# A change to a kernel

A Trainium2 kernel in Tile. Each change is traced through the code before it is run; then its result is given, and at the end why.

## The inputs

From the reference program:

~~~python
D_MODEL = 1024
BATCH = 1
SEQ = 512
DEPTH = 2
HEAD_DIM = 64
N_HEADS_A = D_MODEL // HEAD_DIM
WIDTH_A = N_HEADS_A * HEAD_DIM
N_Q_HEADS_B = D_MODEL // HEAD_DIM
N_KV_HEADS_B = 4
GROUP_B = N_Q_HEADS_B // N_KV_HEADS_B
WIDTH_B = N_Q_HEADS_B * HEAD_DIM
KV_WIDTH_B = N_KV_HEADS_B * HEAD_DIM
WINDOW = 128
Q_BLOCK = 128
ROT_DIM = HEAD_DIM // 4
ROPE_THETA = 500000.0
EPS = 1e-6
N_A_LAYERS = DEPTH // 2
N_B_LAYERS = DEPTH - N_A_LAYERS
DEPTH_2 = 1
D_MIX = D_MODEL
HG_HEADS = 4
HG_DK = 128
HG_DV = 128
HG_WIDTH = HG_HEADS * HG_DV
HG_CHUNK = 64
SA_HEADS = 4
SA_HEAD_DIM = 64
SA_WIDTH = SA_HEADS * SA_HEAD_DIM
IDX_HEADS = 8
IDX_DIM = 32
IDX_TOPK_MAX = 256
IDX_TOPK_DIV = 4
CV_WIDTH = D_MIX - HG_WIDTH - SA_WIDTH
CV_WIDTH_FILTER = 31
D_FF = 4 * D_MODEL
N_MOD = 6
NEG_BIG = -1e30
TINY = 1e-30
D_IN = sum(IN_SIZES)
_drawn_inputs = setup_inputs
def setup_inputs(seed=0):
    out = dict(first_inputs(seed))
    for name, value in second_inputs(seed + 1).items():
        if name != "x":
            out[name + "_2"] = value
    return out
def setup_inputs(seed=0):
    import zlib
    import numpy as np
    out = dict(_drawn_inputs(seed))
    spreads = {}
    factors = {'norm_a_g': 7.429,
     'b_forget': 4.405,
     'qnorm_a_g': 8.0,
     'knorm_a_g': 8.0,
     'kv_norm_g': 8.0,
     'knorm_b_g': 8.0,
     'norm_b_g': 8.0,
     'qnorm_b_g': 8.0,
     'sinks': 64.0,
     'norm_mix_w_2': 31.368,
     'hg_onorm_w_2': 64.0,
     'cv_b_2': 200.0,
     'cv_ln_w_2': 200.0,
     'cv_ln_b_2': 200.0,
     'ada_b_2': 7.212,
     'norm_mlp_w_2': 8.0,
     'cv_w_2': 12.502,
     'mlp_w1_2': 7.846,
     'mlp_w2_2': 7.245}
    for name, (base, spread) in spreads.items():
        noise = np.random.default_rng([zlib.crc32(name.encode()), seed]).standard_normal(out[name].shape)
        drawn = base * np.exp(spread * noise) if base else spread * noise
        out[name] = __import__('jax').numpy.asarray(drawn.astype(out[name].dtype))
    for name, factor in factors.items():
        out[name] = (out[name] * factor).astype(out[name].dtype)
    return out
~~~

## The kernel

This version passes the check below. Parts that the changes do not touch are left out, as marked.

~~~python
from contextlib import ExitStack
import numpy as np
import concourse.bass as bass
import concourse.tile as tile
from concourse import mybir
from concourse._compat import with_exitstack
F32 = mybir.dt.float32
F32R = mybir.dt.float32r
BF16 = mybir.dt.bfloat16
U8 = mybir.dt.uint8
I32 = mybir.dt.int32
AF = mybir.ActivationFunctionType
ALU = mybir.AluOpType
AX = mybir.AxisListType
PSUM = bass.MemoryType.PSUM
DRAM = bass.MemoryType.DRAM
EPS = 1e-6
BIG = 1e30
NEG_BIG = -1e30
TINY = 1e-30
MAGIC = 12582912.0
COLS = {}
_n = 0
for _name, _w in (("kvg", 8), ("nbg", 8), ("qga", 1), ("kga", 1), ("bf", 1), ("qgb", 1), ("kgb", 1),
                  ("cvw", 62), ("cvb", 2), ("lnw", 2), ("lnb", 2), ("lbl", 4), ("adab", 48)):
    COLS[_name] = (_n, _w)
    _n += _w
NCOLS = _n
ROWS = {}
_n = 0
for _name, _w in (("nag", 1024), ("c", 1024), ("nmix", 1024), ("nmlp", 1024), ("fin", 1024),
                  ("onorm", 512), ("sink", 16), ("ropeg", 64), ("freq", 8)):
    ROWS[_name] = (_n, _w)
    _n += _w
NROWS = _n
CONST = {}
_n = 0
for _name, _w in (("ident", 128), ("causal", 128), ("band", 256), ("lev", 384)):
    CONST[_name] = (_n, _w)
    _n += _w
NCONST = _n
def _two_pi_parts():
    rest, parts = 2 * np.pi, []
    for _ in range(4):
        e = np.floor(np.log2(rest))
        c = np.floor(rest / 2.0 ** (e - 11)) * 2.0 ** (e - 11)
        parts.append(float(c))
        rest -= c
    return parts
@with_exitstack
def decoder_kernel(ctx: ExitStack, tc: tile.TileContext, a: dict, out: bass.AP, upto="all"):
    nc = tc.nc
    te, ve, ac, gp, sy = nc.tensor, nc.vector, nc.scalar, nc.gpsimd, nc.sync
    const = ctx.enter_context(tc.tile_pool(name="const", bufs=1))
    s8 = ctx.enter_context(tc.tile_pool(name="s8", bufs=10))
    wpool = ctx.enter_context(tc.tile_pool(name="wpool", bufs=1))
    work = ctx.enter_context(tc.tile_pool(name="work", bufs=1))
    small = ctx.enter_context(tc.tile_pool(name="small", bufs=1))
    psum = ctx.enter_context(tc.tile_pool(name="psum", bufs=1, space=PSUM))
    dram = ctx.enter_context(tc.tile_pool(name="dram", bufs=1, space=DRAM))
    def S8(shape, dt, name):
        return s8.tile(shape, dt, name=name, tag="s8")
    def W2(name, shape=(128, 512), dt=F32, tag="w2"):
        return work.tile(list(shape), dt, name=name, tag=tag, bufs={"w2": 7, "pt": 2}[tag])
    def S4(shape, name, dt=F32):
        return work.tile(list(shape), dt, name=name, tag="s4", bufs=7)
    def U4(name):
        return S4([128, 1024], name)
    def after(i, dep):
        tc.add_manual_dep(i.ins, dep.ins.name, mybir.DependencyInfo(mybir.DependencyClass.NoSync,
                          mybir.DependencyReason.DATA), reason="not before it is needed")
    def R4(name):
        return work.tile([128, 1024], F32, name=name, tag="r4", bufs=3)
    def SM(w, name):
        return small.tile([128, w], F32, name=name, tag=f"sm{w}", bufs=12 if w <= 8 else 6)
    def PM(name, shape=(128, 512), tag="mm"):
        return psum.tile(list(shape), F32, name=name, tag=tag, bufs={"mm": 3, "ss": 2, "tt": 2, "oo": 1}[tag])
    vlast = [None]
    def note(eng, i):
        if eng is ve:
            vlast[0] = i
        return i
    def ts(eng, o, i, s1, op0, s2=None, op1=None, **kw):
        if op1 is None:
            return note(eng, eng.tensor_scalar(o, i, s1, None, op0=op0, **kw))
        return note(eng, eng.tensor_scalar(o, i, s1, s2, op0=op0, op1=op1, **kw))
    def tt(eng, o, x, y, op):
        return note(eng, eng.tensor_tensor(o, x, y, op=op))
    def stt(o, x, s, y, op0, op1, **kw):
        return note(ve, ve.scalar_tensor_tensor(o, x, s, y, op0=op0, op1=op1, **kw))
    xs = [U4("xx") for _ in range(4)]
    sy.dma_start(xs[0], a["x"][0])
    cst = const.tile([128, 512], F32, name="cst")
    ident = cst[:, 0:128]
    causal = cst[:, 128:256]
    band = cst[:, 256:512]
    cols = const.tile([128, NCOLS], F32, name="cols")
    sy.dma_start(ident, a["const"][:, 0:128])
    def col(name, j=0, n=1):
        o = COLS[name][0]
        return cols[:, o + j:o + j + n]
    def row_dma(dst, name, j=0, n=None, eng=None):
        o, w = ROWS[name]
        n = w if n is None else n
        src = a["rows"][0:1, o + j:o + j + n]
        return (eng or ac).dma_start(dst, src.to_broadcast([128, n]))
    nag = R4("nag")
    wq0 = [wpool.tile([128, 2, 512], F32, name="raw", tag="raw", bufs=3) for _ in range(3)]
    row_dma(nag, "nag", eng=sy)
    for q in range(3):
        sy.dma_start(wq0[q], a["wa"][0][:, 2 * q:2 * q + 2, :])
        if q > 0:
            sy.dma_start(xs[q], a["x"][q])
    sy.dma_start(xs[3], a["x"][3])
    sy.dma_start(cols, a["cols"])
    sy.dma_start(cst[:, 128:512], a["const"][:, 128:512])
    rsm = const.tile([128, 88], F32, name="rsm")
    row_dma(rsm, "sink", 0, 88, eng=sy)
    pos_i = const.tile([128, 4], I32, name="pos_i")
    sy.dma_start(pos_i, a["pos"])
    def late_consts(dep):
        for c in ("qga", "qgb"):
            o = COLS[c][0]
            after(ts(ve, cols[:, o:o + 1], cols[:, o:o + 1], -0.125, ALU.mult), dep)
        after(ve.tensor_copy(identb, ident), dep)
        after(ve.tensor_copy(causb, causal), dep)
    identb = const.tile([128, 128], BF16, name="identb")
    causb = const.tile([128, 128], BF16, name="causb")
    mhalf = const.tile([128, 16], F32, name="mhalf")
    gp.memset(mhalf, -0.5)
    ones1 = const.tile([128, 1], F32, name="ones1")
    gp.memset(ones1, 1.0)
    warm = const.tile([128, 1], F32, name="warm")
    ac.activation(warm, ones1, AF.Square)
    qsc = const.tile([128, 1], F32, name="qsc")
    gp.memset(qsc, -0.125)
    klow = [const.tile([128, 4, 512], F32R, name=f"klow{i}") for i in range(2)]
    for t in klow:
        gp.memset(t[64:128, 0:4:2].bitcast(F32), 0.0)
        gp.memset(t[0:64, 1:4:2].bitcast(F32), 0.0)
    def rstd(ss, w, n, name, f=1.0):
        m = SM(w, name + "m")
        ts(ve, m, ss, f / n, ALU.mult, f * EPS, ALU.add)
        r = SM(w, name + "r")
        tt(gp, r, m, mhalf[:, 0:w], ALU.pow)
        return r
    ropes = {}
    def rope_tables():
        pf = SM(4, "pf")
        after(ve.tensor_copy(pf, pos_i), lastn)
        ang = SM(32, "ang")
        tt(ve, ang.rearrange("p (t j) -> p t j", j=8), pf[:, :, None].to_broadcast([128, 4, 8]),
           rsm[:, None, 80:88].to_broadcast([128, 4, 8]), ALU.mult)
        n = SM(32, "n")
        ts(ve, n, ang, 1.0 / (2 * np.pi), ALU.mult, MAGIC, ALU.add)
        ts(ve, n, n, MAGIC, ALU.subtract)
        nh = SM(32, "nh")
        ts(ve, nh, n, 1.0 / 2048, ALU.mult, MAGIC, ALU.add)
        ts(ve, nh, nh, MAGIC, ALU.subtract, 2048.0, ALU.mult)
        nl = SM(32, "nl")
        tt(ve, nl, n, nh, ALU.subtract)
        r = ang
        for c in _two_pi_parts():
            for part in (nh, nl):
                r2 = SM(32, "rr")
                stt(r2, part, -c, r, ALU.mult, ALU.add)
                r = r2
        lim = 3.1415925
        rs = SM(32, "rs")
        ts(ve, rs, r, lim, ALU.min, -lim, ALU.max)
        rc = SM(32, "rc")
        ts(ve, rc, r, float(np.pi / 2), ALU.add)
        m = SM(32, "mm_")
        ts(ve, m, rc, float(np.pi), ALU.is_gt)
        rc2 = SM(32, "rc2")
        stt(rc2, m, float(-2 * np.pi), rc, ALU.mult, ALU.add)
        rc3 = SM(32, "rc3")
        ts(ve, rc3, rc2, lim, ALU.min, -lim, ALU.max)
        sn = SM(32, "sn")
        ac.activation(sn, rs, AF.Sin)
        cs = SM(32, "cs")
        ac.activation(cs, rc3, AF.Sin)
        sn3 = sn.rearrange("p (t j) -> p t j", j=8)
        cs3 = cs.rearrange("p (t j) -> p t j", j=8)
        for w, nm in ((0, "q"), (1, "k")):
            g1 = rsm[:, None, 16 + 32 * w:24 + 32 * w].to_broadcast([128, 4, 8])
            g2 = rsm[:, None, 24 + 32 * w:32 + 32 * w].to_broadcast([128, 4, 8])
            tab = const.tile([128, 4, 2, 2, 8], F32, name="rope" + nm)
            tt(ve, tab[:, :, 0, 0], cs3, g1, ALU.mult)
            tt(ve, tab[:, :, 0, 1], sn3, g1, ALU.mult)
            tt(ve, tab[:, :, 1, 1], cs3, g2, ALU.mult)
            stt(tab[:, :, 1, 0], sn3, -1.0, g2, ALU.mult, ALU.mult)
            ropes[nm] = tab
    gpa = ()
    spare = {"set": None, "n": 0}
    def split_tiles(c):
        spare["n"] += 1
        if spare["set"] is not None and c == 512 and spare["n"] % 5 == 0:
            t = klow[spare["set"]]
            return t[:, 0:2], t[:, 2:4]
        return [wpool.tile([128, 2, c], F32R, name=n, tag=n, bufs=4) for n in ("wh", "wl")]
    def load_group(src, c=512, g=None, gpl=None, pre=(), deps=()):
        res = []
        for half in range(2):
            for q in range(2):
                if len(res) < len(pre):
                    r = pre[len(res)]
                else:
                    r = wpool.tile([128, 2, c], F32, name="raw", tag="raw", bufs=3)
                    sy.dma_start(r, src[:, 4 * half + 2 * q:4 * half + 2 * q + 2, :])
                wh, wl = split_tiles(c)
                if g is None:
                    i = ac.activation(wh, r, AF.Copy), tt(gp if len(res) in (gpa if gpl is None else gpl) else ve, wl, r, wh.bitcast(F32), ALU.subtract)
                    for x, d in zip(i, deps[len(res)] if len(res) < len(deps) else ()):
                        after(x, d)
                else:
                    for k in range(2):
# ... lines 218 to 222 left out
    def mm3(o, pairs):
        n = len(pairs)
        for i, ((lh, ll), (rh, rl)) in enumerate(pairs):
            te.matmul(o, lh, rh, start=i == 0, stop=False)
            te.matmul(o, lh, rl, start=False, stop=False)
            te.matmul(o, ll, rh, start=False, stop=i == n - 1)
    def gemm_t(xt, w, tb, o, ks=range(8), c0=0):
        xh, xl = xt
        n = o.shape[-1]
        mm3(o, [((xh[k // 4][:, k % 4, tb * 128:tb * 128 + 128], xl[k // 4][:, k % 4, tb * 128:tb * 128 + 128]),
                 (w[k // 2][0][:, k % 2, c0:c0 + n], w[k // 2][1][:, k % 2, c0:c0 + n])) for k in ks])
    def gemm_w(xt, w, c0, m, o, half=None):
        xh, xl = xt
        t = slice(0, 512) if half is None else slice(half * 256, half * 256 + 256)
        mm3(o, [((w[k // 2][0][:, k % 2, c0:c0 + m], w[k // 2][1][:, k % 2, c0:c0 + m]),
                 (xh[k // 4][:, k % 4, t], xl[k // 4][:, k % 4, t])) for k in range(8)])
    def new_xt(name):
        return ([S8([128, 4, 512], F32R, name + f"h{i}") for i in range(2)],
                [S8([128, 4, 512], F32R, name + f"l{i}") for i in range(2)])
    def split_ps(xh, xl, ps):
        return ac.activation(xh, ps, AF.Copy), tt(ve, xl, ps, xh.bitcast(F32), ALU.subtract)
    def to_xt(xt, u, tb, shift=None):
        t = slice(tb * 128, tb * 128 + 128)
        for q in range(2):
            pt = PM("pt", (128, 4, 128), "tt")
            xh, xl = xt[0][q][:, :, t], xt[1][q][:, :, t]
            for k in range(4):
                te.transpose(pt[:, k], u[:, (4 * q + k) * 128:(4 * q + k + 1) * 128], ident)
            if shift is None:
                i = split_ps(xh, xl, pt)
# ... lines 253 to 259 left out
    def norm_r(h, u, name):
        ss = SM(1, name + "s")
        last["sq"] = ac.activation(u, h, AF.Square, accum_out=ss)
        return rstd(ss, 1, 1024, name)
    mod = const.tile([128, 48], F32, name="mod")
    ada = {"j": 0, "c": None}
    ADEP = int("1")
    def ada_step(n=1):
        if ada["j"] < 48 and ada["c"] is None:
            crow = U4("crow")
            row_dma(crow, "c")
            cact = R4("cact")
            ac.activation(cact, crow, AF.Tanh, scale=0.5)
            stt(cact, cact, 1.0, crow, ALU.add, ALU.mult)
            ts(ve, cact, cact, 0.5, ALU.mult)
            ada["c"] = cact
        for j in range(ada["j"], min(48, ada["j"] + n)):
            w = R4("adaw")
            sy.dma_start(w, a["ada"][j])
            i = ve.tensor_tensor_reduce(w, w, ada["c"], 1.0, 0.0, op0=ALU.mult, op1=ALU.add, accum_out=mod[:, j:j + 1])
            if ADEP and vlast[0] is not None:
                after(i, vlast[0])
            ada["j"] = j + 1
    hd = {}
    for nm in ("a", "b", "c"):
        hd[nm] = dram.tile([128, 4, 1024], F32, name="hd" + nm)
    cd = dram.tile([16, 512], F32, name="cd")
    xta = new_xt("xa")
    for tb in range(4):
# ... lines 289 to 291 left out
        if tb > 0:
            after(last["sq"], sp[0])
        lastn = stt(u, xx, r, nag, ALU.mult, ALU.mult)
        sp = to_xt(xta, u, tb)
# ... lines 296 to 299 left out
    KD = "g"
    def flush(keep=0):
        for g in list(pending):
            if next(g, None) is None:
                pending.remove(g)
        while len(pending) > keep:
            for g in list(pending):
                if next(g, None) is None:
                    pending.remove(g)
# ... lines 309 to 317 left out
        def scaled():
            res = []
            for q in range(nh // 4):
                t = W2("qd", (128, 4, 64))
                tt(ve, t, ps[:, q * 256:q * 256 + 256].rearrange("p (h d) -> p h d", d=64),
                   r[:, 4 * q:4 * q + 4, None].to_broadcast([128, 4, 64]), ALU.mult)
                res.append(t)
            return res
        return scaled
    def rope(q4, tab):
        U = W2("ropeu", (128, 4, 2, 8))
        V = W2("ropev", (128, 4, 2, 8))
        for x0, t, o in ((0, 0, U), (8, 1, V)):
            tt(gp, o, q4[:, :, None, x0:x0 + 8].to_broadcast([128, 4, 2, 8]),
               tab[:, None, t].to_broadcast([128, 4, 2, 8]), ALU.mult)
        tt(gp, q4[:, :, 0:16], U.rearrange("p h a b -> p h (a b)"), V.rearrange("p h a b -> p h (a b)"), ALU.add)
    def forget():
        wr = W2("wfr", (128, 8, 16))
        ac.dma_start(wr, a["wf"])
        wh = W2("wfh", (128, 8, 16), F32R)
# ... lines 338 to 344 left out
        pt = PM("ptz", (128, 64), "tt")
        for tb in range(4):
            te.transpose(pt[:, tb * 16:(tb + 1) * 16], zr[0:16, tb * 128:(tb + 1) * 128], ident[0:16, 0:16])
        fc = W2("fc", (128, 6, 64))
        z, u, d, s_, t, p = (fc[:, n] for n in range(6))
# ... lines 350 to 362 left out
        pt = PM("ptf", (128, 512), "tt")
        for tb in range(4):
            te.transpose(pt[0:16, tb * 128:(tb + 1) * 128], z[:, tb * 16:(tb + 1) * 16], ident)
        cc = W2("cc")
        ve.tensor_tensor_scan(cc[0:16], ones1[0:16].to_broadcast([16, 512]), pt[0:16], 0.0, op0=ALU.mult,
# ... lines 368 to 383 left out
    def pair_t(ts_, parts, tb):
        pt = PM("pt", (128, 4, 128), "tt")
        for q, t in enumerate(ts_):
            for p in range(2):
                te.transpose(pt[:, 2 * q + p], t[:, 2 * p:2 * p + 2].rearrange("p a b -> p (a b)"), ident)
        for q, (g, hi, lo) in enumerate(parts):
            stack(pt[:, 2 * q:2 * q + 2], g, hi, lo, tb)
    def qk_group(xt, w, parts, tab=None, off=None):
        n = 4 * len(parts)
        for tb in range(4):
# ... lines 394 to 399 left out
            def finish(tb=tb, scaled=scaled):
                qd = scaled()
                for t in qd:
                    if tab is not None:
                        rope(t, tab[:, tb])
                yield 1
                pair_t(qd, parts, tb)
                yield None
            pending.append(finish())
            yield
    def qk_mm(o, q, kh, kl, qs, ks, stop):
        te.matmul(o, q[:, qs], kh[:, ks], start=True, stop=False)
        te.matmul(o, q[:, qs], kl[:, ks], start=False, stop=stop)
    def pair_qk(Q, KH, KL, pl):
        def qk(S, s, i, stop):
            n, h = max(256, 128 * (i + 1)), 2 * pl + s
            qk_mm(S[:, :n], Q[:, h], KH[:, h], KL[:, h], slice(i * 128, i * 128 + 128), slice(0, n), stop)
        return qk
    def run(g):
        for _ in g:
            pass
    def v_group(xt, w, dst, c=512):
        for tb in range(4):
            ps = PM("psv")
            gemm_t(xt, w, tb, ps[:, :c])
            flush(2)
            ac.activation(dst[:, tb], ps[:, :c], AF.Copy)
            yield
    def prob(S, pos_row, n, init, nm, l, name):
        Sp = W2("Sp")
        ve.tensor_tensor_reduce(Sp[:, :n], S, pos_row, 1.0, init, op0=ALU.add, op1=ALU.min, accum_out=nm)
        P = W2("P")
        ac.activation(P[:, :n], Sp[:, :n], AF.Exp, bias=nm, scale=-1.0, accum_out=l)
        return P
    def normalise(P, l):
        rl = SM(1, "rl")
        ve.reciprocal(rl, l)
        gp.tensor_scalar(P, P, rl, 1.0, op0=ALU.mult, op1=ALU.mult)
    cnt = [0, int("5")]
    def evac(o, i):
        cnt[0] += 1
        if cnt[0] % cnt[1]:
            ac.activation(o, i, AF.Copy)
        else:
            ve.tensor_copy(o, i)
    def fox_pair(qk, v, p, pos_of, O):
        for i in range(4):
            n = 128 * (i + 1)
            PT = []
            for s in range(2):
                S = PM("S", tag="ss")
                pos_row, tri = pos_of(s, i)
                qk(S, s, i, not tri)
                if tri:
                    te.matmul(S[:, n - 128:n], identb, causb, start=False, stop=True)
                nm, l = SM(1, "nm"), SM(1, "l")
                P = prob(S[:, :n], pos_row, n, 3e38, nm, l, "fx")
                normalise(P[:, :n], l)
                pt = PM("ptp", (128, 4, 128), "tt")
                for j in range(i + 1):
                    te.transpose(pt[:, j], P[:, j * 128:(j + 1) * 128], ident)
                T = W2("PT", (128, 4, 128), tag="pt")
                evac(T[:, :i + 1], pt[:, :i + 1])
                PT.append(T)
            for j in range(i + 1):
                for s in range(2):
                    te.matmul(O[64 * s:64 * s + 64, i * 128:(i + 1) * 128],
                              v[:, j, (2 * p + s) * 64:(2 * p + s + 1) * 64], PT[s][:, j],
                              start=j == 0, stop=j == i)
            yield
    def gate_unit(xt, w, c0):
        ps = PM("psg")
        gemm_w(xt, w, c0, 128, ps)
        t = W2("tg")
        ac.activation(t, ps, AF.Tanh, scale=0.5)
        y = W2("yg")
        return y, ve.scalar_tensor_tensor(y, t, 1.0, ps, op0=ALU.add, op1=ALU.mult)
    def finish_og(xt, k, o_ap, y):
        og = W2("og")
        stt(og, o_ap, 0.5, y, ALU.mult, ALU.mult)
        xh, xl = xt[0][k // 4][:, k % 4], xt[1][k // 4][:, k % 4]
        gp.tensor_scalar(xh, og, 1.0, 0.0, op0=ALU.mult, op1=ALU.add)
        tt(ve, xl, og, xh.bitcast(F32), ALU.subtract)
    xto = ([None, None], [None, None])
    osb = {}
    def gates(xt, wsrc, half, og, o_of, g=None):
        wg = load_group(wsrc, g=g)
        og[0][half] = S8([128, 4, 512], F32R, "ogh")
        og[1][half] = S8([128, 4, 512], F32R, "ogl")
        for m in range(4):
            y, last = gate_unit(xt, wg, 128 * m)
            finish_og(og, 4 * half + m, o_of(m), y)
        return last
    qkt, vt = {}, {}
    def a_qk(r):
        Q, KH = S8([128, 4, 512], F32R, "Q"), S8([128, 4, 512], F32R, "KH")
        KL = klow[r % 2]
        qkt[r] = Q, KH, KL
        yield from qk_group(xta, wq0 if r == 0 else load_group(a["wa"][r]), ((col("qga"), Q, None), (col("kga"), KH, KL)))
    def a_v(half):
        vt[half] = S8([128, 4, 512], F32, "v")
        yield from v_group(xta, load_group(a["wa"][4 + half]), vt[half])
    def a_fox(p):
        r, pl, half = p // 2, p % 2, p // 4
        Q, KH, KL = qkt[r]
        ck = S4([128, 2, 512], "ck")
        for s in range(2):
            ac.dma_start(ck[:, s], cd[2 * p + s:2 * p + s + 1, :].to_broadcast([128, 512]))
        O = PM("O", tag="oo")
        yield from fox_pair(pair_qk(Q, KH, KL, pl), vt[half], p % 4, lambda s, i: (ck[:, s, :128 * (i + 1)], True), O)
        if pl == 0:
            osb[p // 2] = S4([128, 2, 512], "osb")
        ac.activation(osb[p // 2][:, pl], O, AF.Copy)
        yield
    G = {}
    for w in "q0 q0 q0 q0 v0 v0 R F v0 v0 p0 p0 p0 p0 p0 q1 q1 d2 q1 q1 p1 q2 d2 q2 d2 p1 p1 q2 q2 v1 p1 p2 p2 p2 p2 p3 v1 p3 p3 d2 p1 p3 d2 d2 v1 v1 d2 p4 q3 p2 q3 p3 d2 q3 p4 p4 q3 p4 p5 d2 p5 d2 p5 p5 p4 p6 p6 p6 p6 g0 p6 p7 p7 p7 p7 p5 p7 d2 g1 d2".split():
        n = int(w[1]) if len(w) > 1 else 0
        if w == "F":
# ... lines 518 to 529 left out
        elif w[0] == "g":
            flush()
            lastg = gates(xta, a["wa"][6 + n], n, xto, lambda m, n=n: osb[2 * n + m // 2][:, m % 2])
        else:
            g = G.get(w[:2]) or G.setdefault(w[:2], (a_qk if w[0] == "q" else a_v)(n))
            for _ in range(4 if len(w) == 3 and w[2] == "*" else 1 if len(w) == 2 else int(w[2])):
                next(g, None)
    def residual(xt, wname, src, dst, late, gcast=None, then=None, ks=range(8), gpl=()):
        hs = [S8([128, 2, 1024], F32, "hres") for _ in range(2)]
        for i in range(2):
            for j in range(2):
                after(sy.dma_start(hs[i][:, j], src(2 * i + j)), late)
        for cg in range(2):
            w = load_group(a[wname][cg], gpl=gpl)
            for tb in range(4):
                ps = PM("pso")
                gemm_t(xt, w, tb, ps, ks)
                hv = hs[tb // 2][:, tb % 2, cg * 512:(cg + 1) * 512]
                if gcast is None:
                    tt(ve, hv, ps, hv, ALU.add)
                else:
                    t = W2("gm")
                    tt(ve, t, ps, gcast[:, cg * 512:(cg + 1) * 512], ALU.mult)
                    tt(gp if RPO == 'g' else ve, hv, t, hv, ALU.add)
                if cg == 1:
                    if dst is not None:
                        ac.dma_start(dst[:, tb], hs[tb // 2][:, tb % 2])
                    then(tb, hs[tb // 2][:, tb % 2])
    xtb = new_xt("xb")
    def after_a(tb, h):
        if upto == "A":
            sy.dma_start(out[tb], h)
            return
        u = U4("ub")
        r = norm_r(h, u, "nb")
        ts(ve, u, h, r, ALU.mult)
        to_xt(xtb, u, tb)
    residual(xto, "woa", lambda tb: a["x"][tb], hd["a"], lastg, then=after_a)
    if upto == "A":
        return
    KHb = S8([128, 4, 512], F32R, "KHb")
    KLb = klow[0]
    spare["set"] = 1
    vb = S8([128, 4, 512], F32, "vb")[:, :, 0:256]
    nsink = const.tile([128, 16], F32, name="nsink")
    after(ts(ve, nsink, rsm[:, 0:16], -1.0, ALU.mult), lastg)
    nbg = col("nbg", 0, 8)
    xto = ([None, None], [None, None])
    OT, Qm = {}, {}
    cnt[1] = int("1000")
    def b_kv(_):
        yield from qk_group(xtb, load_group(a["wkv"], g=col("kvg", 0, 8)), ((col("kgb"), KHb, KLb),), ropes["k"], vb)
    def b_q(m):
        Qm[m] = [S8([128, 4, 512], F32R, "Qb") for _ in range(2)]
        yield from qk_group(xtb, load_group(a["wb"][m], g=nbg), tuple((col("qgb"), q, None) for q in Qm[m]),
                            ropes["q"])
    def b_attn(m, n):
        Qs = Qm[m]
        if (m, 0) not in OT:
            for i in range(2):
                OT[m, i] = S4([128, 2, 512], "OT")
        k0, nk = (0, 128) if n == 0 else ((n - 1) * 128, 256)
        nm, l = SM(8, "nm8"), SM(8, "l8")
        Ps = [S4([128, 4, 256], "Pb") for _ in range(2)]
        for s in range(2):
            for i2 in range(2):
                S = PM("S", (128, 2, 256), tag="ss")
                for ii in range(2):
                    i = 2 * i2 + ii
                    qk_mm(S[:, ii], Qs[i // 2][:, 2 * (i % 2) + s], KHb[:, 2 * m + s], KLb[:, 2 * m + s],
                          slice(n * 128, n * 128 + 128), slice(k0, k0 + 256), True)
                for ii in range(2):
                    i = 2 * i2 + ii
                    j = s * 4 + i
                    Sp = W2("Spb")
                    ve.tensor_tensor_reduce(Sp[:, :nk], S[:, ii, :nk], band[:, 256 - nk:256], 1.0,
                                            nsink[:, m * 8 + j:m * 8 + j + 1], op0=ALU.add, op1=ALU.min,
                                            accum_out=nm[:, j:j + 1])
                    ac.activation(Ps[s][:, i, :nk], Sp[:, :nk], AF.Exp, bias=nm[:, j:j + 1], scale=-1.0,
                                  accum_out=l[:, j:j + 1])
            yield
        e = SM(8, "e8")
        tt(ve, e, nm, rsm[:, m * 8:m * 8 + 8], ALU.add)
        ac.activation(e, e, AF.Exp)
        rl = SM(8, "rl8")
        tt(ve, rl, l, e, ALU.add)
        ve.reciprocal(rl, rl)
        O = PM("Ob", (128, 4, 128), tag="oo")
        nkb = nk // 128
        PTs = {}
        for s in range(2):
            for i in range(4):
                j = s * 4 + i
                gp.tensor_scalar(Ps[s][:, i, :nk], Ps[s][:, i, :nk], rl[:, j:j + 1], 1.0, op0=ALU.mult, op1=ALU.mult)
            for kb in range(nkb):
                pt = PM("ptp", (128, 4, 128), "tt")
                for i in range(4):
                    te.transpose(pt[:, i], Ps[s][:, i, kb * 128:kb * 128 + 128], ident)
                T = W2("PT", (128, 4, 128), tag="pt")
                evac(T, pt)
                PTs[s, kb] = T
            yield
        for kb in range(nkb):
            for s in range(2):
                g = 2 * m + s
                te.matmul(O[64 * s:64 * s + 64], vb[:, n - nkb + 1 + kb, g * 64:g * 64 + 64],
                          PTs[s, kb], start=kb == 0, stop=kb == nkb - 1)
        for i in range(2):
            evac(OT[m, i][:, :, n * 128:(n + 1) * 128], O[:, 2 * i:2 * i + 2])
        yield
    G = {}
    for w in "k0 k0 k0 k0 q0 q0 q0 x01 x01 x01 q0 q1 d2 x01 x01 x02 x03 x02 x03 x03 x03 x03 x02 x00 q1 d2 x02 x00 d2 q1 d2 x02 d2 q1 x00 x11 x10 x11 d2 x00 x00 g0 x11 x13 x11 x13 x12 x11 x12 d2 x12 x12 x10 x13 x12 d2 x13 x10 x10 x13 x10 g1".split():
        n = int(w[1])
        if w[0] == "d":
            ada_step(n)
        elif w[0] == "x":
            if w not in G:
                flush()
                G[w] = b_attn(n, int(w[2]))
            next(G[w], None)
        elif w[0] == "g":
            flush()
            lastg = gates(xtb, a["wb"][2 + n], n, xto, lambda i, n=n: OT[n, i // 2][:, i % 2], g=nbg)
        else:
            g = G.get(w[:2]) or G.setdefault(w[:2], (b_q if w[0] == "q" else b_kv)(n))
            for _ in range(4 if len(w) == 3 and w[2] == "*" else 1 if len(w) == 2 else int(w[2])):
                next(g, None)
    ada_step(max(0, int("40") - ada["j"]))
    ada["c"] = None
    def mod_col(part):
        c = mod[:, part * 8:part * 8 + 8]
        tt(ve, c, c, col("adab", part * 8, 8), ALU.add)
        return c
    def mod_row(part, name, w=None):
        r = R4(name)
        if w is not None:
            row_dma(r, w)
        mod_col(part)
        for q in range(2):
            pt = PM("ptm", (128, 4, 128), "tt")
            for k in range(4):
                j = part * 8 + 4 * q + k
                te.transpose(pt[:, k], mod[:, j:j + 1].to_broadcast([128, 128]), ident)
            o = r[:, q * 512:(q + 1) * 512]
            if w is None:
                ac.activation(o, pt.rearrange("p a b -> p (a b)"), AF.Copy)
            else:
                stt(o, pt.rearrange("p a b -> p (a b)"), 1.0, o, ALU.add, ALU.mult)
        return r
    A1 = mod_row(1, "A1", "nmix")
    sh1 = mod_col(0)
    xtc = new_xt("xc")
    def after_b(tb, h):
        if upto == "B":
            sy.dma_start(out[tb], h)
            return
        u = U4("uc")
        r = norm_r(h, u, "nc")
        stt(u, h, r, A1, ALU.mult, ALU.mult)
        to_xt(xtc, u, tb, sh1)
    residual(xto, "wob", lambda tb: hd["a"][:, tb], hd["b"], lastg, then=after_b)
    if upto == "B":
        return
    levf = W2("levf")[:, 0:384]
    sy.dma_start(levf, a["const"][:, 512:896])
    idc = const.tile([128, 64], F32, name="idc")
    tt(ve, idc, ident[:, 0:64], ident[:, 64:128], ALU.add)
    levm = const.tile([128, 6, 64], U8, name="levm")
    ve.tensor_copy(levm, levf.rearrange("p (l j) -> p l j", j=64))
    gpc = [int(x) for x in "0123"]
    gpo = [int(x) for x in "0"]
    cnt[1] = int("1000")
    LAG = "v"
    SELP = "p"
    RPO = "v"
    bigc = const.tile([128, 1], F32, name="bigc")
    gp.memset(bigc, BIG)
    st = {}
    glu_t = {}
    pos_m = {}
    def score(tb):
        n = 128 * (tb + 1)
        sct = work.tile([128, 2, 512], F32, name="sct", tag="r4", bufs=3)
        sc, cur = sct[:, 0], sct[:, 1]
        for h in range(8):
            S = PM("Si", tag="ss")
# ... lines 716 to 727 left out
    def select(tb, sct):
        if not pos_m:
            posm = S4([128, 1152], "posm", BF16)
            pos_m.update({1: posm[:, 0:256], 2: posm[:, 256:640], 3: posm[:, 640:1152]})
        n = 128 * (tb + 1)
        sc, cur = sct[:, 0], sct[:, 1]
# ... lines 734 to 750 left out
        if "p" in SELP:
            ac.activation(pos_m[tb], gt[:, :n], AF.Identity, scale=-BIG, bias=bigc)
        else:
            ts(ve, pos_m[tb], gt[:, :n], -BIG, ALU.mult, BIG, ALU.add)
    lbt = SM(4, "lbt")
    lbl = col("lbl", 0, 4)
    after(tt(ve, lbt, lbl, lbl, ALU.subtract), lastg)
    ac.activation(lbt, lbt, AF.Exp)
    lbr = SM(4, "lbr")
    ve.reciprocal(lbr, lbt)
    tt(ve, lbt, lbt, lbr, ALU.mult)
    lb = const.tile([128, 4], F32, name="lb")
    tt(ve, lb, lbt, lbt, ALU.subtract)
    oml = const.tile([128, 4], F32, name="oml")
    ts(ve, oml, lb, -1.0, ALU.mult, 1.0, ALU.add)
    xtm = ([None, None], [None, None])
    def mix_out(q, k, o, f=1.0):
        for part in xtm:
            if part[q] is None:
                part[q] = S8([128, 4, 512], F32R, "xm")
        xh, xl = xtm[0][q][:, k], xtm[1][q][:, k]
        last["m"] = ac.activation(xh, o, AF.Copy, scale=f)
        if f == 1.0:
            tt(ve, xl, o, xh.bitcast(F32), ALU.subtract)
        else:
            stt(xl, o, f, xh.bitcast(F32), ALU.mult, ALU.subtract)
    def hg_gates(hh):
        w = load_group(a["w2"][2 + 2 * hh], gpl=gpc)
        kG = S8([128, 4, 512], F32, "kG")
        qv = S8([128, 4, 512], F32, "qv")
# ... lines 781 to 783 left out
        for j in range(2):
# ... lines 785 to 787 left out
            E = W2("E")
# ... lines 789 to 801 left out
            ve.tensor_tensor_scan(kG[:, 2 + j], reset, la, 0.0, op0=ALU.mult, op1=ALU.add)
            yield
        for j in range(2):
            ps = PM("pshq")
# ... lines 806 to 809 left out
        st["f", hh] = kG, qv, last
        yield
    def hg_values(hh, kG, qv, last):
        gg = S4([128, 4, 256], "gg")
        onr = W2("onr", (128, 256))
        after(row_dma(onr, "onorm", 256 * hh, 256), last)
        w = load_group(a["w2"][3 + 2 * hh], gpl=gpc)
        gv = qv[:, 2:4].rearrange("p a (b c) -> p (a b) c", c=256)
        for tb in range(4):
# ... lines 819 to 827 left out
            if tb % 2:
                yield
    def hg_head(h, kG, qv, gv, gg):
        jj = h % 2
        q, k, G = qv[:, jj], kG[:, jj], kG[:, 2 + jj]
        Gl = G.rearrange("p (c t) -> p c t", t=64)[:, :, 63]
        of = SM(24, "of")
# ... lines 835 to 847 left out
        AT = W2("AT", (128, 4, 128), tag="pt")
        gp.memset(AT[64:128, :, 0:64], 0.0)
        D = W2("D", (128, 4, 64))
        OFF = S4([128, 6, 128], "OFF")
        def blocks(x, y):
            ps = PM("psA", (128, 4, 64), "ss")
            for c in range(4):
                for s in range(2):
                    t = slice(c * 128 + s * 64, c * 128 + s * 64 + 64)
                    te.matmul(ps[64 * s:64 * s + 64, c], x[:, t], y[:, t], start=True, stop=True)
            return ps
        tt(ve, D, blocks(k, q), idc[:, None, :].to_broadcast([128, 4, 64]), ALU.mult)
        for lev in range(9):
            if lev in (3, 6):
                yield
            b = 1 << lev
            npair = 512 // (2 * b)
            vw = lambda t: t.rearrange("p (n s b) -> p n s b", s=2, b=b)
            X = W2("X")
            if lev < 6:
# ... lines 868 to 870 left out
            else:
                nb = b // 64
                v5 = lambda t: t.rearrange("p (n s c t) -> p n s c t", s=2, c=nb, t=64)
                ofv = of[:, (lev - 6) * 8:(lev - 6) * 8 + 8].rearrange("p (n s c) -> p n s c", s=2, c=nb)
                tt(ve, v5(X)[:, :, 1], v5(G)[:, :, 1],
# ... lines 876 to 900 left out
        for s in range(2):
            r = slice(64 * s, 64 * s + 64)
            ac.activation(AT[r, :, r], D[r], AF.Copy)
        yield
        off = {(0, 1): 0, (2, 3): 1, (0, 2): 2, (0, 3): 3, (1, 2): 4, (1, 3): 5}
        O = PM("Oh", (128, 4, 128), tag="oo")
# ... lines 907 to 910 left out
        on = W2("on", (128, 4, 128))
# ... lines 912 to 919 left out
        pt = PM("pth", (128, 4, 128), "tt")
        for tb in range(4):
            te.transpose(pt[:, tb], on[:, tb], ident)
        mix_out(0, h, pt.rearrange("p a b -> p (a b)"))
        yield
    siw = const.tile([128, 4, 8], F32, name="siw")
    svw = qst = kst = glu = sqk = cv = None
    def u_sv():
        nonlocal svw
        wv = load_group(a["w2v"], 264, gpl=gpc)
        svw = S4([128, 4, 256], "svw")
        for tb in range(4):
            ps = PM("psv2")
            gemm_t(xtc, wv, tb, ps[:, :264])
            ac.activation(svw[:, tb], ps[:, :256], AF.Copy)
            ts(ve, siw[:, tb], ps[:, 256:264], float(8 ** -0.5), ALU.mult)
    def u_iq():
        nonlocal qst, kst
        wi = load_group(a["w2i"], 288, gpl=gpc)
        qst = {}
        kst = W2("kst", (128, 4, 128), F32R)
        ptk = None
        for tb in range(4):
            ps = PM("psi")
            gemm_t(xtc, wi, tb, ps[:, :288])
            it = S4([128, 9, 3, 32], "it")
            p3 = ps[:, :288].rearrange("p (h d) -> p h d", d=32)
            itr = it.bitcast(F32R)
            ac.activation(itr[:, 0:8, 0:2], p3[:, 0:8, None].to_broadcast([128, 8, 2, 32]), AF.Copy)
            ac.activation(itr[:, 8, 0:3:2], p3[:, 8, None].to_broadcast([128, 2, 32]), AF.Copy)
            tt(ve, itr[:, 0:8, 2], p3[:, 0:8], it[:, 0:8, 0], ALU.subtract)
            tt(ve, itr[:, 8, 1], p3[:, 8], it[:, 8, 0], ALU.subtract)
            ptk = PM("ptk", (128, 4, 128), "tt")
            te.transpose(ptk[0:96, 0], it[:, 8].rearrange("p a b -> p (a b)"), ident)
            ac.activation(kst[0:96, tb], ptk[0:96, 0], AF.Copy)
            if tb > 0:
                qst[tb] = S4([128, 8, 128], "qst", F32R)
                for q in range(2):
                    pt = PM("pti", (128, 4, 128), "tt")
                    for k in range(4):
                        te.transpose(pt[0:96, k], it[:, 4 * q + k].rearrange("p a b -> p (a b)"), ident)
                    evac(qst[tb][0:96, 4 * q:4 * q + 4], pt[0:96])
    def u_cu():
        nonlocal glu
        wc = load_group(a["w2"][1], gpl=gpc)
        glu = S4([128, 2, 512], "glu")
        psa = []
        for m in (2, 3, 0, 1):
            ps = PM("psc")
            gemm_w(xtc, wc, 128 * m, 128, ps)
            if m >= 2:
                t = W2("tc")
                ac.activation(t, ps, AF.Tanh, scale=0.5)
                psa.append(t)
            else:
                stt(glu[:, m], psa[m], 1.0, ps, ALU.add, ALU.mult)
    def u_sqk():
        nonlocal sqk
        wqk = load_group(a["w2"][0], gpl=gpc)
        sqk = S8([128, 4, 512], F32R, "Qs"), S8([128, 4, 512], F32R, "KHs"), klow[0]
        for tb in range(4):
            ps = PM("psqk")
            gemm_t(xtc, wqk, tb, ps)
            t = W2("qd", (128, 2, 4, 64))
            ac.activation(t, ps.rearrange("p (q h d) -> p q h d", q=2, d=64), AF.Copy)
            pair_t((t[:, 0], t[:, 1]), ((qsc, sqk[0], None), (ones1, sqk[1], sqk[2])), tb)
            if tb % 2:
                yield
    def u_dsa(ps):
        for p in ps:
            O = PM("Od", tag="oo")
            yield from fox_pair(pair_qk(*sqk, p), svw, p, lambda s, i: (causal, False) if i == 0 else (pos_m[i], False), O)
            mix_out(1, p, O)
            yield
    def u_cv(ms=(0, 1)):
        nonlocal cv
        if cv is None:
            cv = S4([128, 2, 512], "cv")
        for m in ms:
            w0 = COLS["cvw"][0] + 31 * m
            ts(ve, cv[:, m], glu[:, m], cols[:, w0 + 30:w0 + 31], ALU.mult)
            for j in range(30):
                d = 30 - j
                stt(cv[:, m, d:512], glu[:, m, 0:512 - d], cols[:, w0 + j:w0 + j + 1], cv[:, m, d:512], ALU.mult, ALU.add)
            ac.activation(cv[:, m], cv[:, m], AF.Identity, bias=col("cvb", m), scale=0.5)
    def u_ln():
        ct = S4([128, 4, 256], "ct")
        for q in range(2):
            pt = PM("ptc", (128, 2, 2, 128), "tt")
            for t2 in range(2):
                for m in range(2):
                    tb = 2 * q + t2
                    te.transpose(pt[:, t2, m], cv[:, m, tb * 128:(tb + 1) * 128], ident)
            for t2 in range(2):
                tb = 2 * q + t2
                st = SM(6, "bst")
                x = pt[:, t2].rearrange("p a b -> p (a b)")
                ve.bn_stats(st, x)
                mv = SM(2, "bmv")
                ve.bn_aggr(mv, st)
                vr = SM(1, "vr")
                ts(ve, vr, mv[:, 1:2], EPS, ALU.add)
                rr = SM(1, "rrc")
                tt(gp, rr, vr, mhalf[:, 0:1], ALU.pow)
                ts(ve, ct[:, tb], x, mv[:, 0:1], ALU.subtract, rr, ALU.mult)
        for m in range(2):
            pt = PM("ptd", (128, 4, 128), "tt")
            for tb in range(4):
                te.transpose(pt[:, tb], ct[:, tb, m * 128:(m + 1) * 128], ident)
            zz = W2("zz")
            ac.activation(zz, pt.rearrange("p a b -> p (a b)"), AF.Identity, bias=col("lnb", m), scale=col("lnw", m))
            th = W2("th")
            ac.activation(th, zz, AF.Tanh, scale=0.5)
            stt(zz, th, 1.0, zz, ALU.add, ALU.mult)
            mix_out(1, 2 + m, zz, 0.5)
    ORDER = "iq sv s2 s3 f0 f0 f0 s1 v0 v0 t2 f1 f1 f1 cu h1 h1 t3 h0 h1 h0 c1 sqk h1 h0 t1 sqk h0 v1 d1 d1 d1 d1 d1 d0 v1 d0 d0 d0 c0 h2 h2 h2 ln h3 d0 h3 h3 h2 h3".split()
    gens = {}
    def unit(w):
        k, n = w[0], int(w[1]) if w[1].isdigit() else None
        if w == "sqk":
            return u_sqk()
        if k == "f":
            return hg_gates(n)
        if k == "v":
            return hg_values(n, *st["f", n])
        if k == "d":
            return u_dsa((n,))
        return hg_head(n, *st["v", n // 2])
    for w in ORDER:
        k, n = w[0], int(w[1]) if w[1].isdigit() else None
        if w in ("cu", "iq", "sv", "ln"):
            {"cu": u_cu, "iq": u_iq, "sv": u_sv, "ln": u_ln}[w]()
        elif w == "sqk" or k in "fvhd":
            if w not in gens:
                gens[w] = unit(w)
            next(gens[w])
        elif k == "s":
            st["s", n] = score(n)
        elif k == "t":
            select(n, st["s", n])
        else:
            u_cv((n,))
    g1 = mod_row(2, "g1")
    A2 = mod_row(4, "A2", "nmlp")
    sh2 = mod_col(3)
    xtf = new_xt("xf")
    def after_c(tb, h):
        if upto == "C":
            sy.dma_start(out[tb], h)
            return
        u = U4("ud")
        r = norm_r(h, u, "nd")
        stt(u, h, r, A2, ALU.mult, ALU.mult)
        to_xt(xtf, u, tb, sh2)
    residual(xtm, "wo2", lambda tb: hd["b"][:, tb], hd["c"], last["m"], gcast=g1, then=after_c, ks=[int(x) for x in "45671023"], gpl=gpo)
    if upto == "C":
        return
# ... lines 1077 to 1080 left out
    for g in range(4):
# ... lines 1082 to 1111 left out
        if g == 2:
            hs = [S4([128, 1024], "hfin") for _ in range(4)]
            for i in range(4):
                after(sy.dma_start(hs[i], hd["c"][:, i]), lastm)
        for cg in range(2):
            w = load_group(a["w2m"][2 * g + cg])
            for tb in range(4):
# ... lines 1119 to 1146 left out
                else:
# ... lines 1148 to 1150 left out
                    stt(o[:, 512:], hs[tb][:, 512:], r, fin[:, 512:], ALU.mult, ALU.mult)
                    sy.dma_start(out[tb][:, 512:], o[:, 512:])
                    ac.activation(o[:, 0:512], o[:, 0:512], AF.Copy, scale=r)
                    ac.dma_start(out[tb][:, 0:512], o[:, 0:512])
def _tform(w, c=512):
    w = w.reshape(8, 128, -1, c)
    return w.transpose(2, 1, 0, 3)
def _pc(v):
    return v.reshape(-1, 128).T
def _layout(i):
    f = np.float32
    A = {}
# ... lines 1163 to 1178 left out
    hq, hf, hi, hg, sq, sk, sv, iq, ik, iw, cu = (w[:, o[n]:o[n + 1]] for n in range(11))
    cat = lambda *t: np.concatenate(t, axis=1)
    A["w2i"] = _tform(cat(iq, ik), 288)[0]
    A["w2v"] = _tform(cat(sv, iw), 264)[0]
    A["w2"] = np.stack([_tform(t)[0] for t in (cat(sq, sk), cu, cat(hf[:, :256], hq[:, :256]), cat(hi[:, :256], hg[:, :256]),
                                                cat(hf[:, 256:], hq[:, 256:]), cat(hi[:, 256:], hg[:, 256:]))])
    A["wo2"] = _tform(i["w_out_2"][0])
# ... lines 1186 to 1188 left out
    def put(name, v, rows=slice(None)):
        c, n = COLS[name]
        cols[rows, c:c + n] = v
    two = lambda g: np.tile(g.reshape(64), 2)[:, None]
# ... lines 1193 to 1207 left out
    def rput(name, v):
        c, n = ROWS[name]
        rows[0, c:c + n] = v.reshape(-1)
# ... lines 1211 to 1229 left out
    for lev in range(6):
        b = 1 << lev
        c[:, 512 + 64 * lev:576 + 64 * lev] = (p // (2 * b) == j // (2 * b)) & (p // b % 2 == 0) & (j // b % 2 == 1)
    A["const"] = c
    return {n: np.ascontiguousarray(v) for n, v in A.items()}
def kernel(**inputs):
    import concourse.bacc as bacc
    from concourse.bass_utils import run_bass_kernel_spmd
    arrays = _layout({n: np.asarray(v) for n, v in inputs.items()})
    nc = bacc.Bacc("TRN2", target_bir_lowering=False, num_devices=1)
    aps = {n: nc.dram_tensor(f"in_{n}", v.shape, mybir.dt.from_np(v.dtype), kind="ExternalInput").ap()
           for n, v in arrays.items()}
    out = nc.dram_tensor("out_0", (4, 128, 1024), F32, kind="ExternalOutput").ap()
    with tile.TileContext(nc) as tc:
        decoder_kernel(tc, aps, out)
    r = run_bass_kernel_spmd(nc, [{f"in_{n}": v for n, v in arrays.items()}], core_ids=[0])
    return r.results[0]["out_0"].reshape(1, 512, 1024)
~~~

## The check

Each version is built for the chip and then run in the instruction-level simulator with its race detector on. The run must end, and the outputs must be finite and agree with the reference within bounds. A version can fail by a data race, a semaphore race, a deadlock, NaN or inf, wrong values, a read of memory that it has not written, or a refusal by the build. The simulator fills memory that was never written with NaN and refuses most reads of bytes that still belong to an earlier tile. Tile gives a tile its slot at its first write; tiles of one tag take their slots in the order in which the code first writes them, while other ready work may be reordered; a deadlock over slots is found when the kernel is built. The race detector takes semaphore waits and drains, with what follows from them, as order. Queue order serves between TensorE's matmuls and transposes, except in the row-tile case below; on another engine it does not order a compute instruction's write after an earlier compute instruction's read, whatever the distance. It also counts as data races, when nothing orders them, two engines on one PSUM bank and 32-partition quadrant, reads included; two matmuls from different row tiles of one tiling mode into one bank and quadrant; and two Pool instructions in which different Q7 cores both read or both write the same 16 partitions, the cores being counted from each operand's start partition. A wait on an engine's compute instruction covers its earlier compute instructions. Most reads of SBUF or PSUM bytes last written under another tensor's name are refused, padding included.

## Change 1, to the kernel above

~~~diff
--- before.py
+++ after.py
@@ -61,9 +61,9 @@
     def S8(shape, dt, name):
         return s8.tile(shape, dt, name=name, tag="s8")
     def W2(name, shape=(128, 512), dt=F32, tag="w2"):
-        return work.tile(list(shape), dt, name=name, tag=tag, bufs={"w2": 7, "pt": 2}[tag])
+        return work.tile(list(shape), dt, name=name, tag=tag, bufs={"w2": 8, "pt": 3}[tag])
     def S4(shape, name, dt=F32):
-        return work.tile(list(shape), dt, name=name, tag="s4", bufs=7)
+        return work.tile(list(shape), dt, name=name, tag="s4", bufs=6)
     def U4(name):
         return S4([128, 1024], name)
     def after(i, dep):
@@ -638,7 +638,7 @@
             evac(OT[m, i][:, :, n * 128:(n + 1) * 128], O[:, 2 * i:2 * i + 2])
         yield
     G = {}
-    for w in "k0 k0 k0 k0 q0 q0 q0 x01 x01 x01 q0 q1 d2 x01 x01 x02 x03 x02 x03 x03 x03 x03 x02 x00 q1 d2 x02 x00 d2 q1 d2 x02 d2 q1 x00 x11 x10 x11 d2 x00 x00 g0 x11 x13 x11 x13 x12 x11 x12 d2 x12 x12 x10 x13 x12 d2 x13 x10 x10 x13 x10 g1".split():
+    for w in "k0 k0 k0 k0 q0 q0 q0 x01 x01 x01 q0 q1 d2 x01 x01 x02 x03 x02 x03 x03 x03 x03 x02 x00 q1 d2 x02 x00 d2 q1 d2 x02 d2 q1 x00 x11 x11 d2 x00 x00 g0 x11 x13 x11 x13 x12 x11 x12 x13 x13 d2 x12 x12 x10 x12 d2 x10 x10 x13 x10 x10 g1".split():
         n = int(w[1])
         if w[0] == "d":
             ada_step(n)
~~~

### Trace

1. Hunks.
- `W2`: tag `w2` goes from 7 to 8 slots and tag `pt` from 2 to 3 (pool `work`, SBUF).
- `S4`: tag `s4` goes from 7 to 6 slots. This touches `xx`, `u`, `ck`, `osb`, `OT`, `Pb`, `crow`, `posm`, `qst`, `it`, `svw`, `glu`, `gg`, `OFF`, `cv`, `ct`, `hfin`.
- Layer-B order string: the tail reorders `x10`..`x13` and `d2`.

2. Space per partition. `w2` adds 512×4 = 2048 B, `pt` adds 4×128×4 = 2048 B, and `s4` drops 1024×4 = 4096 B. The net change is 0.

3. Generator counts. `b_attn` yields 2 (scores) + 2 (transposes) + 1 = 5 times. New tail after `q1`: x00 x11 x11 d2 x00 x00 g0 x11 x13 x11 x13 x12 x11 x12 x13 x13 d2 x12 x12 x10 x12 d2 x10 x10 x13 x10 x10 g1.
- x11: 5. x13: 5. x12: 5. x10: 5. x00: 2 earlier + 3.
- `d2` occurs 3 times in this tail, as before.
- All blocks finish before `g1`, and `OT[1,*]` is still made at the first x11.

4. Do six `s4` slots serve the layer-B tail? `Ps[0]` is written in step 1 and read in step 3; `Ps[1]` is written in step 2 and read in step 4.
- x11 steps 1-2 hold 2, beside x00's `Ps[1]` and `OT[0,0..1]`: 5. `crow` is dead once `cact` is formed.
- `g0` frees `OT[0,*]`. x11.3 frees one, x13.1 takes one, x11.4 frees one (1 live). x13.2 gives 2, x12.1 gives 3.
- x11.5 first writes `OT[1,0..1]`: 5. x12.2: 6.
- x13.3 and x13.4 free two, x12.3-4 free two, and x10 takes two.
- The peak is 6, which fits.

5. `pt` slots in that tail. x13 writes 4 `PT` tiles, but its matmuls stand in step 5, after x12.3, x12.4 and x10.3. With 3 slots this counts as 4 or more live tiles, and the passing code already needs 4 from 2 slots in one block. Resolving the disagreement: the matmul order `kb, s` reads (0,0), (1,0), (0,1), (1,1), while the write order is (0,0), (0,1), (1,0), (1,1).
- With 2 slots, the matmul on (0,0) needs only (0,0) and frees a slot for (1,0). This works because Tile reorders ready work, and the two `s` halves lie in different quadrants of `O`.
- So x13's matmuls can be pulled ahead of x12's transposes' evacuation if `O` (`oo`, 1 slot) is free.

6. `oo` order. First writes follow code order: x11.5, x12.5, x10 not yet, x13.5, x10.5. The string reads "x13 x13 d2 x12 x12 x10 x12 d2 x10 x10 x13". So x12.5 writes its `Ob` before x13.5 does.
- `PT` first-write order: x13's four, then x12's four.
- x13's `PT` tiles are freed only by `te.matmul(O[64 * s:64 * s + 64], ..., PTs[s, kb], ...)` into x13's `Ob`.
- x13's `Ob` must come after x12's `Ob` is written and evacuated, since `"oo": 1` and the tag keeps code order.
- x12's matmuls need x12's `PT` tiles, which are written after all four of x13's. n=3 gives `nk=256`, `nkb=2`, so four tiles against 3 slots.
- x13's fourth `PT` waits for a slot that only x13's matmul frees, which waits on x12's `Ob`, which waits on `PT` tiles behind x13's fourth. The cycle is closed on every schedule.

7. Does the passing string hold the same pattern? The head reads x02 x03 x02 x03 x03 x03 x03 x02: x03 completes steps 3-5 before x02.3. The old tail has x11.3-5, then x12.3, x12.4, x10.2, x13.3, x12.5, x13.4, x10.3, x10.4, x13.5, x10.5. There `Ob` order x11, x12, x13, x10 matches `PT` order, so the inversion is new.

8. Other `s4` users, briefly.
- Layer A: `osb[0..2]` plus `ck` before `g0` stays within 6.
- Second stage: `svw` + `qst`×3 + `it` is 5. Later `svw`, `posm`, `gg`, `glu`, `cv` and `OFF` of two interleaved heads (h1, h0) come to about 7, depending on lifetimes in the left-out lines of `hg_head` and `score`. This is a possible second cycle, later in the program.
- `hfin`×4 uses lines left out.

9. Weighing. Space is unchanged, and no operand or index is new. The inversion between `pt` and `oo` order for x13 and x12 is certain from printed lines and comes first. A shortage of `s4` slots would give the same kind of fault. The forecast is a deadlock over slots, found when the kernel is built.

Verdict before the run: it deadlocks (chance of passing: 4 in 100).

### Result

The version deadlocked.

~~~text
DeadlockException: Deadlock detected!
Tile PT_5252 (needed by I-5253, InstActivation from kernel.py::442) is waiting for a slot of tag 'pt' of pool 'work' (bufs=3); all of that tag's slots are held by PT_5227, PT_5234, PT_5245.
Tile ptp_5278 (needed by I-5279, InstMatmult from kernel.py::627) is waiting for a slot of tag 'tt' of pool 'psum' (bufs=2); all of that tag's slots are held by ptp_5247, ptp_5271.
Tile pso_5616 (needed by I-5617, InstMatmult from kernel.py::226) is waiting for a slot of tag 'mm' of pool 'psum' (bufs=3); all of that tag's slots are held by psg_5467, psg_5500, psg_5533.
Tile wh_5726 (needed by I-5728, InstActivation from kernel.py::213) is waiting for a slot of tag 'wh' (without tag= or offset=, a tile's tag is its name) of pool 'wpool' (bufs=4); all of that tag's slots are held by wh_5594, wh_5600, wh_5606, wh_5612.
Tile raw_6005 (needed by I-6006, InstDMACopy from kernel.py::210) is waiting for a slot of tag 'raw' (without tag= or offset=, a tile's tag is its name) of pool 'wpool' (bufs=3); all of that tag's slots are held by raw_5724, raw_5730, raw_5736.
If the tiles on a line above must be live at the same time, raise bufs= for their tag or give some of them another tag.
  line 1243, in kernel: with tile.TileContext(nc) as tc:
~~~

## Trying a fix

Step 6 found this fault. PT_5252 is x13's fourth tile; PT_5227, PT_5234 and PT_5245, its first three, hold the 3 pt slots. ptp_5278 belongs to x12. The reordered string set it off; x13's fifth step must precede x12's third, restoring agreement between pt and oo order.

~~~diff
--- before.py
+++ after.py
@@ -639,5 +639,5 @@
         yield
     G = {}
-    for w in "k0 k0 k0 k0 q0 q0 q0 x01 x01 x01 q0 q1 d2 x01 x01 x02 x03 x02 x03 x03 x03 x03 x02 x00 q1 d2 x02 x00 d2 q1 d2 x02 d2 q1 x00 x11 x11 d2 x00 x00 g0 x11 x13 x11 x13 x12 x11 x12 x13 x13 d2 x12 x12 x10 x12 d2 x10 x10 x13 x10 x10 g1".split():
+    for w in "k0 k0 k0 k0 q0 q0 q0 x01 x01 x01 q0 q1 d2 x01 x01 x02 x03 x02 x03 x03 x03 x03 x02 x00 q1 d2 x02 x00 d2 q1 d2 x02 d2 q1 x00 x11 x11 d2 x00 x00 g0 x11 x13 x11 x13 x12 x11 x12 x13 x13 x13 d2 x12 x12 x10 x12 d2 x10 x10 x10 x10 g1".split():
         n = int(w[1])
         if w[0] == "d":
~~~

With x13's fifth step third in its run, pt and oo both go x11, x13, x12, x10, and x13's first matmul can free a slot for its fourth PT. Step counts, space and the s4 peak of 6 stay. The risk is a second deadlock that this one hid: in the second stage s4 reaches about 6 only if OFF is first written at level 6 or later, likely but left out. The final stage also rests partly on left-out lines. Chance of passing: 77 in 100.

The patched version passed the check.

The run confirms the diagnosis and that the new slot counts, six `s4` included, build and pass; the patched version was not run on a chip. The patch cures the fault for the check and keeps every count, but gives up x13's late fifth step, which the change had between x10's third and fourth. "x13's fifth step must precede x12's third" is too strong: before x12's fifth suffices. The count of `OFF` guessed at left-out lines, as it said.

## Why change 1 failed

The deciding rule is the check's: tiles of one tag are first written in code order. A block whose `PT` tiles outnumber the `pt` slots is therefore safe only while no block whose `PT` tiles come later puts its `Ob` ahead of it in the order of `oo`. Before the change the tail kept x11, x12, x13, x10 in both tags, which let two `pt` slots serve. The cycle lies in the slot plan itself.

On a chip. The build stops while the instructions are being ordered, so no program exists and nothing reaches a chip.

The trace in hindsight. The forecast was right, and by the real cause: step 6 decided it, with step 7 showing the inversion new. Step 7's quote of the old tail, "x11.3-5, then x12.3, x12.4, x10.2", skips x13.1-2 and x12.1-2 but gives the order of `PT` and `Ob` correctly. Step 5's last line is false as it stands: a free `oo` slot does not let x13's matmuls go ahead, because x13's `Ob` may only be first written after x12's; step 6 supplies that rule without withdrawing the line. Step 8 rested on left-out lines of `hg_head` and `score`, and its "about 7" was a guess. The patched version keeps six `s4` slots and passes, so the "possible second cycle" does not exist.

To carry over. When a hand-written interleaving of generator steps is reordered, list the first-write order per pool tag; if one block's tiles exceed the tag's slots and are freed only through a single-slot tag, no block whose tiles come later in the first tag may come ahead of that block in the single-slot tag. Keeping the blocks in the same order in both tags avoids this.
